# A change to a kernel

A Trainium2 kernel in Tile. Each change is traced through the code before it is run; then its result is given, and at the end why.

## The inputs

From the reference program:

~~~python
D_MODEL = 1024
BATCH = 1
SEQ = 1024
DEPTH = 2
PLE_DIM = 256
N_EVEN = (DEPTH + 1) // 2
N_ODD = DEPTH // 2
S5_WIDTH = D_MODEL // 2
S5_GROUP = 16
S5_GROUPS = S5_WIDTH // S5_GROUP
S5_STATE = 64
SB_HEAD_DIM = 64
SB_HEADS = (D_MODEL // 2) // SB_HEAD_DIM
SB_WIDTH = SB_HEADS * SB_HEAD_DIM
MIX_WIDTH = S5_WIDTH + SB_WIDTH
IN_WIDTH = S5_WIDTH + 3 * SB_WIDTH
Q_BLOCK = 128
POOL_WINDOWS = (2, 4, 8, 16)
POOL_GROUP = D_MODEL // len(POOL_WINDOWS)
D_FF = 4 * D_MODEL
EPS = 1e-6
DT_MIN = 1e-3
DT_MAX = 1e-1
kernel_name = "hybrid_s5_stickbreak_pool_trunk"
_first_inputs = setup_inputs
_narrow_inputs = setup_inputs
~~~

The reference program's inputs, by name, type and shape:

~~~text
x: float32 [1, 1024, 1024]
p: float32 [2, 1, 1024, 256]
ln_mix_even: float32 [1, 1024]
w_in_even: float32 [1, 1024, 2048]
s5_lambda_re: float32 [1, 32, 64]
s5_lambda_im: float32 [1, 32, 64]
s5_log_dt: float32 [1, 32]
s5_b_re: float32 [1, 32, 64, 16]
s5_b_im: float32 [1, 32, 64, 16]
s5_c_re: float32 [1, 32, 16, 64]
s5_c_im: float32 [1, 32, 16, 64]
s5_d: float32 [1, 512]
s5_w_glu: float32 [1, 512, 512]
sb_q_gain: float32 [1, 64]
sb_k_gain: float32 [1, 64]
w_out_even: float32 [1, 1024, 1024]
ln_mix_odd: float32 [1, 1024]
pool_w: float32 [1, 4, 256, 256]
pool_scale: float32 [1, 1024]
ln_mlp: float32 [2, 1024]
w_mlp_up: float32 [2, 1024, 4096]
w_mlp_down: float32 [2, 4096, 1024]
ln_ple: float32 [2, 1024]
w_ple_gate: float32 [2, 1024, 1024]
w_ple_up: float32 [2, 256, 1024]
~~~

## The kernel

This version passes the check below. Parts that the changes do not touch are left out, as marked.

~~~python
import math
from contextlib import ExitStack
import numpy as np
import concourse.bass as bass
import concourse.tile as tile
from concourse import mybir
from concourse.masks import make_identity
F32 = mybir.dt.float32
F32R = mybir.dt.float32r
BF16 = mybir.dt.bfloat16
I32 = mybir.dt.int32
AF = mybir.ActivationFunctionType
ALU = mybir.AluOpType
PSUM = bass.MemoryType.PSUM
P = 128
SEQ = 1024
HT = 512
# ... lines 18 to 25 left out
CST, CST_N = {}, 0
for _n, _w in (("ident", 128), ("sel", 32), ("selT", 128), ("mask", 128), ("corr", 64)):
# ... lines 28 to 30 left out
G_EVEN, G_ODD, G_POOL, G_MLP, G_PLE = 0, 8, 16, (24, 32), (40, 48)
class Kern:
    def __init__(self, ctx, tc, A):
# ... lines 34 to 40 stand in the diff
        if bufs is None:
            bufs = self.bufs.get(tag, 1)
# ... lines 43 to 48 stand in the diff
    def const(self, shape, name, dt=F32):
        return self.sb.tile(shape, dt, tag="c_" + name, name=name, bufs=1)
    def consts(self):
        nc, A, v = self.nc, self.A, self.nc.vector
# ... lines 53 to 55 left out
        self.ident, self.sel, self.selT = cut["ident"], cut["sel"], cut["selT"]
# ... lines 57 to 63 left out
        v.tensor_copy(out=self.identb, in_=cut["ident"])
        v.tensor_copy(out=self.maskb, in_=cut["mask"])
        self.qg = self.const([P, 2], "qg")
# ... lines 67 to 73 stand in the diff
        ap = b[0][0:shape[0], b[1]:b[1] + n]
        b[1] += n
        if dt != F32:
            ap = ap.bitcast(dt)
        if len(shape) > 2:
            names = "abcd"[:len(shape) - 1]
            ap = ap.rearrange(f"p ({' '.join(names)}) -> p {' '.join(names)}", **dict(zip(names, shape[1:])))
# ... lines 81 to 85 left out
    def exp_small(self, x, out):
# ... lines 87 to 91 left out
        v.tensor_scalar(out=k, in0=r, scalar1=1.0 / math.log(2.0), scalar2=MAGIC, op0=ALU.mult, op1=ALU.add)
        v.tensor_single_scalar(out=k, in_=k, scalar=-MAGIC, op=ALU.add)
        v.scalar_tensor_tensor(out=r, in0=k, scalar=-LN2_HI, in1=r, op0=ALU.mult, op1=ALU.add)
        v.scalar_tensor_tensor(out=r, in0=k, scalar=-LN2_LO, in1=r, op0=ALU.mult, op1=ALU.add)
        v.tensor_single_scalar(out=q, in_=r, scalar=1.0 / 5040, op=ALU.mult)
        for c in (720, 120, 24, 6, 2, 1):
            v.scalar_tensor_tensor(out=q, in0=q, scalar=1.0 / c, in1=r, op0=ALU.add, op1=ALU.mult)
        v.scalar_tensor_tensor(out=q, in0=q, scalar=1.0, in1=m, op0=ALU.add, op1=ALU.mult)
        v.tensor_single_scalar(out=k, in_=k, scalar=127.0, op=ALU.add)
# ... lines 101 to 103 left out
    def sincos_small(self, x, s, c):
        v = self.nc.vector
        k, r, r2, ps, pc, m, m1 = (self.s5_small(f"sc{i}") for i in range(7))
        ki = self.s5_small("sci").bitcast(I32)
        kj = self.s5_small("scj").bitcast(I32)
        v.tensor_scalar(out=k, in0=x, scalar1=2.0 / math.pi, scalar2=MAGIC, op0=ALU.mult, op1=ALU.add)
        v.tensor_single_scalar(out=k, in_=k, scalar=-MAGIC, op=ALU.add)
        for i, p in enumerate((PIO2_1, PIO2_2, PIO2_3)):
            v.scalar_tensor_tensor(out=r, in0=k, scalar=-p, in1=x if i == 0 else r, op0=ALU.mult, op1=ALU.add)
        v.tensor_tensor(out=r2, in0=r, in1=r, op=ALU.mult)
        v.tensor_single_scalar(out=ps, in_=r2, scalar=1.0 / 362880, op=ALU.mult)
        for a in (-1.0 / 5040, 1.0 / 120, -1.0 / 6):
            v.scalar_tensor_tensor(out=ps, in0=ps, scalar=a, in1=r2, op0=ALU.add, op1=ALU.mult)
        v.scalar_tensor_tensor(out=ps, in0=ps, scalar=1.0, in1=r, op0=ALU.add, op1=ALU.mult)
        v.tensor_single_scalar(out=pc, in_=r2, scalar=-1.0 / 3628800, op=ALU.mult)
        for a in (1.0 / 40320, -1.0 / 720, 1.0 / 24, -0.5):
            v.scalar_tensor_tensor(out=pc, in0=pc, scalar=a, in1=r2, op0=ALU.add, op1=ALU.mult)
        v.tensor_single_scalar(out=pc, in_=pc, scalar=1.0, op=ALU.add)
# ... lines 122 to 124 left out
        v.tensor_scalar(out=m1, in0=m, scalar1=-1.0, scalar2=1.0, op0=ALU.mult, op1=ALU.add)
# ... lines 126 to 137 left out
    def s5_params(self):
        nc, A = self.nc, self.A
# ... lines 140 to 152 left out
        S = self.s5_small
# ... lines 154 to 159 left out
        AR2 = self.s5t([P, 16, 2, 9])
        AI2 = self.s5t([P, 16, 2, 9])
# ... lines 162 to 179 left out
        v.tensor_tensor(out=fi, in0=t0, in1=t1, op=ALU.subtract)
# ... lines 181 to 183 left out
        for n in (1, 2, 4):
            br_ = AR[:, :, n:n + 1].to_broadcast([P, 16, n])
            bi_ = AI[:, :, n:n + 1].to_broadcast([P, 16, n])
            xr, xi = AR[:, :, 1:n + 1], AI[:, :, 1:n + 1]
            yr, yi = AR[:, :, n + 1:2 * n + 1], AI[:, :, n + 1:2 * n + 1]
            tt = tp[:, :, 0:n]
            mu(yr, xr, br_)
            mu(tt, xi, bi_)
            v.tensor_tensor(out=yr, in0=yr, in1=tt, op=ALU.subtract)
            mu(yi, xr, bi_)
            mu(tt, xi, br_)
            v.tensor_tensor(out=yi, in0=yi, in1=tt, op=ALU.add)
        g.tensor_copy(out=AR2[:, :, 1, :], in_=AR)
        g.tensor_copy(out=AI2[:, :, 1, :], in_=AI)
        self.mag8 = S("mag8")
# ... lines 199 to 203 left out
        for lv in range(9):
            yr, yi = S(f"rr{lv}"), S(f"ri{lv}")
            mu(yr, xr, xr)
            mu(t0, xi, xi)
            v.tensor_tensor(out=yr, in0=yr, in1=t0, op=ALU.subtract)
            v.scalar_tensor_tensor(out=yi, in0=xr, scalar=2.0, in1=xi, op0=ALU.mult, op1=ALU.mult)
            if lv >= 2:
                mu(t0, yr, yr)
                mu(t1, yi, yi)
                v.tensor_tensor(out=t0, in0=t0, in1=t1, op=ALU.add)
                v.tensor_scalar(out=t0, in0=t0, scalar1=-0.5, scalar2=1.5, op0=ALU.mult, op1=ALU.add)
                mu(yr, yr, t0)
                mu(yi, yi, t0)
                self.rot.append((yr, yi))
            xr, xi = yr, yi
        B2 = self.s5t([P, 16, 2, 16])
        tb = self.t([P, 16, 16], "t2", name="tb")
        fr_ = fr.unsqueeze(2).to_broadcast([P, 16, 16])
        fi_ = fi.unsqueeze(2).to_broadcast([P, 16, 16])
        mu(B2[:, :, 0, :], bre, fr_)
        mu(tb, bim, fi_)
        v.tensor_tensor(out=B2[:, :, 0, :], in0=B2[:, :, 0, :], in1=tb, op=ALU.subtract)
        mu(B2[:, :, 1, :], bim, fr_)
        mu(tb, bre, fi_)
        v.tensor_tensor(out=B2[:, :, 1, :], in0=B2[:, :, 1, :], in1=tb, op=ALU.add)
        self.AR2, self.AI2, self.B2 = AR2, AI2, B2
        self.turned = [self.s5t([P, 4, 2, 16]) for _ in range(3)]
        self.cmask = self.s5t([P, P])
        g.memset(self.cmask, 1.0)
# ... lines 233 to 239 stand in the diff
        ms = slice(4 * gt, 4 * gt + 4)
        for lv in range(7):
            n = 1 << lv
            er, ei = (x[:, ms].unsqueeze(2).to_broadcast([P, 4, n]) for x in self.rot[lv])
            xr, xi = co[:, :, 0:n], si[:, :, 0:n]
            yr, yi = co[:, :, n:2 * n], si[:, :, n:2 * n]
            tt = self.t([P, 2, 4, 64], "t2", name="tt")
            ta, tb = tt[:, 0, :, 0:n], tt[:, 1, :, 0:n]
            g.tensor_tensor(out=yr, in0=xr, in1=er, op=ALU.mult)
            g.tensor_tensor(out=ta, in0=xi, in1=ei, op=ALU.mult)
            g.tensor_tensor(out=yi, in0=xr, in1=ei, op=ALU.mult)
            g.tensor_tensor(out=tb, in0=xi, in1=er, op=ALU.mult)
# ... lines 252 to 261 stand in the diff
        neg = lambda o, i: g.tensor_single_scalar(out=o, in_=i, scalar=-1.0, op=ALU.mult)
        g.tensor_copy(out=BS[:, :, 1, :], in_=B2[:, :, 0, :])
        neg(BS[:, :, 0, :], B2[:, :, 1, :])
        g.tensor_copy(out=C2[:, :, 0, :], in_=cre)
# ... lines 266 to 285 stand in the diff
                    nc.tensor.matmul(pk[0:16, m], self.B2[rows, 4 * gt + m, ri, :],
                                     ca[rows, 2 * m + ri].rearrange("p j h -> p (j h)"),
                                     start=(ri == 0), stop=(ri == 1))
            nc.scalar.copy(out=kt[:, g2::2], in_=pk[0:16])
        k0 = kt[:, :, 0:16]
        dI = self.t([16, 8, 16], "t2", name="dI")
# ... lines 292 to 343 stand in the diff
        S = []
        for ri in range(2):
            a, b = t("ra"), t("rb")
            tt(v, a, V[ri], co, ALU.mult)
            tt(v, b, V[1 - ri], si, ALU.mult)
            tt(v, a, a, b, ALU.add if ri == 0 else ALU.subtract)
# ... lines 350 to 366 stand in the diff
                nc.tensor.matmul(py[:, m], U[:, gl], M[:, gl], start=True, stop=False)
                for ri in range(2):
                    nc.tensor.matmul(py[:, m], X[rows, ri, m, :],
                                     ca[rows, 2 * m + ri].rearrange("p j h -> p (j h)"),
# ... lines 371 to 381 stand in the diff
            nc.scalar.copy(out=hi, in_=src)
        else:
# ... lines 384 to 393 stand in the diff
        raw = self.t([P, 1024], tags[0], name="wr")
        hi, lo = (self.t([P, 1024], tags[1], F32R, name="w") for _ in range(2))
        self.nc.sync.dma_start(out=raw, in_=src)
        self.split(raw, hi, lo, hi_eng, self.wlo)
        return tuple(t.rearrange("p (k n) -> p k n", k=K) for t in (hi, lo))
    def gemm(self, ps, w, m, x):
        K = len(x)
        cs = slice(m * P, (m + 1) * P)
        for k in range(K):
            (wh, wl), (xh, xl) = (w[0][:, k, cs], w[1][:, k, cs]), x[k]
            for i, (a, b) in enumerate(((wh, xh), (wl, xh), (wh, xl))):
                self.nc.tensor.matmul(ps, a, b, start=(k == 0 and i == 0), stop=(k == K - 1 and i == 2))
    def gemm_wide(self, ps, w, x):
        for k in range(8):
            xh, xl = x[k]
            for i in range(3):
                for p, (wh, wl) in zip(ps, w):
                    a, b = ((wh, xh), (wl, xh), (wh, xl))[i]
                    self.nc.tensor.matmul(p, a[:, k], b, start=(k == 0 and i == 0), stop=(k == 7 and i == 2))
    def norm_add(self, hf, x, add_eng):
        nc = self.nc
        if self.acc[hf] is None:
            self.acc[hf] = self.t([P, HT], "t2", name="acc")
            nc.scalar.activation(out=self.acc[hf], in_=x, func=AF.Square)
        else:
            sq = self.t([P, HT], "t2", name="sq")
            nc.scalar.activation(out=sq, in_=x, func=AF.Square)
            e = nc.vector if add_eng == "v" else nc.gpsimd
            e.tensor_tensor(out=self.acc[hf], in0=self.acc[hf], in1=sq, op=ALU.add)
    def rsqrt(self, ps, n, out):
        nc, v = self.nc, self.nc.vector
        a = self.t([P, HT], "t2", name="ra")
        nc.scalar.activation(out=a, in_=ps, func=AF.Ln, bias=self.eps, scale=1.0 / n)
        nc.scalar.activation(out=out, in_=a, func=AF.Exp, scale=-0.5)
        nc.scalar.activation(out=a, in_=out, func=AF.Square)
        v.scalar_tensor_tensor(out=a, in0=ps, scalar=n * EPS, in1=a, op0=ALU.add, op1=ALU.mult)
# ... lines 430 to 436 stand in the diff
    def order(self, ins, after):
        if after is not None:
            self.tc.add_manual_dep(ins.ins, after.ins.name, mybir.DependencyInfo(
                mybir.DependencyClass.NoSync, mybir.DependencyReason.DATA), reason="order")
    def gained(self, x, gcol, hi, lo):
# ... lines 442 to 450 stand in the diff
        x = []
        for k in range(0, 8, 2):
            t = self.u([P, 2, HT], "x")
            self.order(self.nc.sync.dma_start(out=t, in_=self.A["x"][hf][:, k:k + 2, :]), after)
            x += [t[:, 0, :], t[:, 1, :]]
        return x
    def proj_u(self):
# ... lines 458 to 461 left out
        x = [[self.u([P, 2, HT], "x") for _ in range(4)] for hf in range(2)]
        load = lambda hf, k: nc.sync.dma_start(out=x[hf][k], in_=self.A["x"][hf][:, 2 * k:2 * k + 2, :])
        w = []
        for k in range(4):
            load(0, k)
            if k < 2:
                w.append(self.wload(self.A["w_in"][k], 8))
            for i in range(2):
                self.final(0, 2 * k + i, x[0][k][:, i, :], G_EVEN, "g")
        for j in (2, 3):
            w.append(self.wload(self.A["w_in"][j], 8))
# ... lines 473 to 479 stand in the diff
        for j in range(4):
            self.put_u(0, j, ps[j])
        for k in range(8):
            self.final(1, k, x[1][k // 2][:, k % 2, :], G_EVEN)
        for j in range(4):
            ps = self.p([P, HT], "mm")
            self.gemm(ps, w[j], 0, self.xg[1])
# ... lines 487 to 500 stand in the diff
                                     in0=sp(ps), in1=sp(self.r[hf]), op=ALU.mult)
    def qk_dst(self, which, hf, j):
        return (self.k if which else self.q)[hf][j // 2][:, j % 2, :]
# ... lines 504 to 510 stand in the diff
        nc.scalar.activation(out=sq, in_=d, func=AF.Square)
        nc.tensor.matmul(self.st[32 * j:32 * j + 32], self.sel, sq, start=True, stop=True)
        if j == 3:
# ... lines 514 to 520 stand in the diff
    def put_v(self, hf, j, ps):
# ... lines 522 to 548 stand in the diff
                    if last:
                        nc.tensor.matmul(pz[:, b1 - b0 - P:b1 - b0], self.identb, self.maskb, start=False, stop=True)
                    nc.scalar.copy(out=zs[:, n * N + b0:n * N + b1], in_=pz[:, 0:b1 - b0])
            v.tensor_single_scalar(out=na.bitcast(I32), in_=zs.bitcast(I32), scalar=-2147483648, op=ALU.bitwise_or)
            v.tensor_single_scalar(out=rz, in_=zs, scalar=0.0, op=ALU.max)
            nc.scalar.activation(out=na, in_=na, func=AF.Exp)
            nc.scalar.activation(out=na, in_=na, func=AF.Ln, bias=1.0)
# ... lines 556 to 576 stand in the diff
                    nc.scalar.copy(out=wT[:, k0 * P:k1 * P], in_=pt[:, 0:(k1 - k0) * P])
                else:
                    v.tensor_copy(out=wT[:, k0 * P:k1 * P], in_=pt[:, 0:(k1 - k0) * P])
            for n, o in enumerate(hs):
                head = 2 * pair + o
                for kb in range(nk):
                    self.last_pe = nc.tensor.matmul(self.avp[64 * o:64 * o + 64, i * P:(i + 1) * P],
                                                    self.v[kb // 2][:, kb % 2, head * 64:head * 64 + 64],
# ... lines 585 to 594 stand in the diff
                yield
            if n >= ahead:
                back(units[n - ahead])
                yield
    def glu(self):
        nc = self.nc
        with self.tc.high_priority():
            for k in range(4):
                self.last_act = nc.scalar.activation(out=self.Y[k], in_=self.Y[k], func=AF.Gelu_apprx_tanh)
                self.order(self.last_act, self.last_y)
            self.preload()
        yield
        w = [self.wload(self.A["w_glu"][i], 4) for i in range(2)]
        sp = lambda x: x.rearrange("p (t c) -> p t c", t=8)
        z = [self.u([P, 8, P], "z") for _ in range(4)]
        for hf in range(2):
            cs = slice(64 * hf, 64 * hf + 64)
            Yp = self.act(4, "Yp")
            for k in range(4):
                self.split(self.Y[k][:, :, cs], *(sp(x) for x in Yp[k]))
            for m in range(4):
                ps = self.p([P, HT], "mm")
                self.gemm(ps, w[m // 2], m % 2, Yp)
                copied = nc.scalar.copy(out=z[m][:, :, cs], in_=sp(ps))
                yield
        with self.tc.high_priority():
            for m in range(4):
                self.last_act = nc.scalar.activation(out=z[m], in_=z[m], func=AF.Sigmoid)
                self.order(self.last_act, copied)
            self.preload()
# ... lines 625 to 653 stand in the diff
                if self.r[hf] is None:
                    self.norm_end(hf)
                hi, lo = hid[hf][m]
                t = self.t([P, HT], "t2", name="relu")
                v.scalar_tensor_tensor(out=t, in0=ps, scalar=0.0, in1=self.r[hf], op0=ALU.max, op1=ALU.mult)
# ... lines 659 to 666 stand in the diff
                self.gemm(ps, dn[m // 2], m % 2, hid[hf])
# ... lines 668 to 673 stand in the diff
    def ple_setup(self, i, hf):
        raw = self.t([P, 2, HT], "wr", name="pt")
        self.nc.sync.dma_start(out=raw, in_=self.A["p"][i, hf])
        hi, lo = self.u([P, 2, HT], "pth", F32R), self.u([P, 2, HT], "ptl", F32R)
        self.split(raw, hi, lo)
        return [(hi[:, k, :], lo[:, k, :]) for k in range(2)]
    def ple(self, i, halves, h):
        nc, v = self.nc, self.nc.vector
        pt = {hf: self.ple_setup(i, hf) for hf in halves}
        x = {hf: self.xg[hf] for hf in halves}
        for n in range(2):
            wu = self.wload(self.A["w_pu"][i, n], 2)
            for m in range(4):
                w = self.wload(self.A["w_gate"][i, 4 * n + m], 8)
                for hf in halves:
                    hk = h[hf][4 * n + m]
                    ps = self.p([P, HT], "mm")
                    self.gemm(ps, w, 0, x[hf])
# ... lines 692 to 698 stand in the diff
                    self.last_act = nc.scalar.activation(out=sg, in_=sg, func=AF.Sigmoid)
                    v.tensor_tensor(out=sg, in0=sg, in1=pu, op=ALU.mult)
                    v.tensor_tensor(out=hk, in0=hk, in1=sg, op=ALU.add)
# ... lines 702 to 708 stand in the diff
    def pool(self, hf, h):
        nc, v = self.nc, self.nc.vector
        xg = self.xg[hf]
        self.preload()
        for m in range(8):
            gi = m // 2
            w = 2 << gi
            ps = self.p([P, HT], "mm")
            if m % 4 == 0:
                pw = self.wload(self.A["pool_w"][m // 4], 4)
            wt = [t[:, 2 * (gi % 2):2 * (gi % 2) + 2] for t in pw]
            self.gemm(ps, wt, m % 2, xg[2 * gi:2 * gi + 2])
            if m == 0:
                self.norm_end(hf)
            z = self.t([P, 16 + HT], "t2", name="pz")
            if hf == 0:
                nc.gpsimd.memset(z[:, 0:16], 0.0)
            else:
                nc.scalar.copy(out=z[:, 0:16], in_=self.halo[:, m, :])
            v.tensor_tensor(out=z[:, 16:], in0=ps, in1=self.r[hf], op=ALU.mult)
            if hf == 0:
                nc.scalar.copy(out=self.halo[:, m, :], in_=z[:, HT:])
            cur, d = z, 1
            for lv in range(gi + 1):
                nx = self.t([P, 16 + HT], "t2", name="win")
                v.tensor_tensor(out=nx[:, 2 * d - 1:], in0=cur[:, 2 * d - 1:], in1=cur[:, d - 1:16 + HT - d], op=ALU.add)
# ... lines 735 to 737 left out
            v.scalar_tensor_tensor(out=cur[:, 16:], in0=cur[:, 16:], scalar=1.0 / w, in1=z[:, 16:],
                                   op0=ALU.mult, op1=ALU.subtract)
            v.scalar_tensor_tensor(out=h[m], in0=cur[:, 16:], scalar=self.gain[:, G_POOL + m:G_POOL + m + 1], in1=h[m],
                                   op0=ALU.mult, op1=ALU.add)
            self.final(hf, m, h[m], G_MLP[1])
            yield
        self.r[hf] = None
    def preload(self):
        load = lambda: self.nc.scalar.preload_act_table_set("natural_log_exp_and_others")
        if self.last_act is None:
            return load()
        with self.tc.issue_after(self.last_act.ins):
            load()
    def build(self):
        nc, v = self.nc, self.nc.vector
        self.acc, self.av, self.pair_end, self.last_act = {}, {}, {}, None
        self.xg, self.r = [None, None], [None, None]
        self.wlo = "v"
        self.preload()
# ... lines 757 to 794 stand in the diff
            run(self.mlp(0, f, (0, 1), h))
        self.halo = self.const([P, 8, 16], "halo")
        run(self.ple(0, (0,), h))
        ple_b = self.ple(0, (1,), h)
# ... lines 799 to 805 stand in the diff
        run(self.mlp(1, 1, (0,), h))
        run(self.mlp(1, 0, (1,), h))
        run(self.mlp(1, 1, (1,), h))
# ... lines 809 to 814 stand in the diff
def run(gen):
    for _ in gen:
        pass
def weaving(main, bg, rate):
    due = 0.0
    for at in main:
        due += rate
        while due >= 1.0:
            next(bg, None)
            due -= 1.0
        yield at
def weave(main, bg, rate):
    run(weaving(main, bg, rate))
def _layout(inp):
    f = {k: np.asarray(a) for k, a in inp.items()}
    c = np.ascontiguousarray
    col = lambda a: a.reshape(-1, P).T
    A = {}
    def cols(w, n):
        k = w.shape[0] // P
        return c(w.reshape(k, P, -1, n).transpose(2, 1, 0, 3).reshape(-1, P, k * n))
    A["x"] = c(f["x"][0].T.reshape(8, P, 2, HT).transpose(2, 1, 0, 3))
# ... lines 837 to 843 stand in the diff
    A["w_pu"] = np.stack([cols(w, 512) for w in f["w_ple_up"]])
    A["pool_w"] = c(f["pool_w"][0].reshape(2, 2, 2, P, 256).transpose(0, 3, 1, 2, 4).reshape(2, P, 1024))
    st = lambda a: a.reshape(16, 2, 64, -1).transpose(1, 2, 0, 3).reshape(P, -1)
    ld = np.broadcast_to(f["s5_log_dt"][0][:, None], (32, 64))
    A["s5par"] = c(np.concatenate([st(f["s5_lambda_re"][0]), st(f["s5_lambda_im"][0]), st(ld)], 1))
    A["s5b"] = c(np.stack([st(f["s5_b_re"][0]), st(f["s5_b_im"][0])], 1).reshape(P, 2, 16, 16))
    A["s5c"] = c(np.stack([st(f[n][0].transpose(0, 2, 1)) for n in ("s5_c_re", "s5_c_im")], 1).reshape(P, 2, 16, 16))
    A["d16"] = c(f["s5_d"][0].reshape(32, 16).T)
    two = lambda a: np.concatenate([a, a])[:, None]
    A["gain"] = c(np.concatenate(
        [col(f["ln_mix_even"][0]), col(f["ln_mix_odd"][0]), col(f["pool_scale"][0]), col(f["ln_mlp"][0]), col(f["ln_mlp"][1]),
         col(f["ln_ple"][0]), col(f["ln_ple"][1]), two(f["sb_q_gain"][0]), two(f["sb_k_gain"][0])], 1))
    cst = np.zeros((P, CST_N), np.float32)
    put = lambda n, a: cst.__setitem__((slice(None), slice(CST[n][0], CST[n][0] + CST[n][1])), a)
    i = np.arange(P)
    put("ident", np.eye(P))
    sel = np.zeros((P, 32))
    sel[i, i // 64] = 1
    put("sel", sel)
    selT = np.zeros((P, P))
    for j in range(4):
        selT[32 * j + i // 64, i] = 1
    put("selT", selT)
    put("mask", np.where(i[None, :] < i[:, None], 0.0, NEG))
    corr = np.ones((4, 16))
    for g in range(4):
        w = 2 << g
        corr[g, :w] = w / (np.arange(w) + 1.0)
    put("corr", np.broadcast_to(corr.reshape(1, 64), (P, 64)))
    A["cst"] = cst
    return A
def kernel(**inputs):
    import concourse.bacc as _bacc
    from concourse.bass_utils import run_bass_kernel_spmd as _run
    nc = _bacc.Bacc("TRN2", target_bir_lowering=False, num_devices=1)
    arrays, A = {}, {}
    for name, a in _layout(inputs).items():
        arrays["in_" + name] = a
        A[name] = nc.dram_tensor("in_" + name, a.shape, mybir.dt.from_np(a.dtype), kind="ExternalInput").ap()
    A["out"] = nc.dram_tensor("out_h", (8, P, SEQ), F32, kind="ExternalOutput").ap()
# ... lines 884 to 887 left out
    got = np.asarray(r.results[0]["out_h"])
    return np.ascontiguousarray(got.reshape(1024, SEQ).T)[None]
~~~

## The check

Each version is built for the chip and then run in the instruction-level simulator with its race detector on. The run must end, and the outputs must be finite and agree with the reference within bounds. A version can fail by a data race, a semaphore race, a deadlock, NaN or inf, wrong values, a read of memory that it has not written, or a refusal by the build. The simulator fills memory that was never written with NaN and refuses most reads of bytes that still belong to an earlier tile. Tile gives a tile its slot at its first write; tiles of one tag take their slots in the order in which the code first writes them, while other ready work may be reordered; a deadlock over slots is found when the kernel is built.

## Change 1, to the kernel above

~~~diff
--- before.py
+++ after.py
@@ -34,7 +34,7 @@
         self.tc, self.nc, self.A = tc, tc.nc, A
         self.sb = ctx.enter_context(tc.tile_pool(name="sb", bufs=1))
         self.ps = ctx.enter_context(tc.tile_pool(name="ps", bufs=1, space=PSUM))
-        self.bufs = dict(t2=7, u=36, r0=1, r1=1, wr=2, wh=8, mm=2, b1=6)
+        self.bufs = dict(t2=7, u=28, at=8, r0=1, r1=1, wr=2, wh=8, mm=2, z=2, b=2, av=1, st=1)
         self.n = 0
     def t(self, shape, tag, dt=F32, name=None, bufs=None):
         self.n += 1
@@ -43,6 +43,8 @@
         return self.sb.tile(shape, dt, tag=tag, name=f"{name or tag}_{self.n}", bufs=bufs)
     def u(self, shape, name, dt=F32):
         return self.t(shape, "u", dt, name)
+    def a(self, shape, name, dt=F32):
+        return self.t(shape, "at", dt, name)
     def p(self, shape, tag, dt=F32):
         self.n += 1
         return self.ps.tile(shape, dt, tag=tag, name=f"{tag}_{self.n}", bufs=self.bufs[tag])
@@ -67,7 +69,7 @@
         v.tensor_single_scalar(out=self.qg[:, 0:1], in_=self.gain[:, 56:57], scalar=0.125, op=ALU.mult)
         v.tensor_copy(out=self.qg[:, 1:2], in_=self.gain[:, 57:58])
     def s5_block(self):
-        self.blk = [[self.u([P, 1024], "s5blk"), 0] for _ in range(4)]
+        self.blk = [[self.t([P, 1024], "wh", name="s5blk"), 0] for _ in range(4)]
     def s5t(self, shape, dt=F32):
         n = int(np.prod(shape[1:]))
         b = next(b for b in self.blk if b[1] + n <= 1024)
@@ -233,7 +235,7 @@
         g.memset(self.cmask[:, 0:1], 0.0)
     def s5_tables(self, gt):
         g = self.nc.gpsimd
-        tab = self.u([P, 2, 4, P], "tab")
+        tab = self.a([P, 2, 4, P], "tab")
         co, si = tab[:, 0], tab[:, 1]
         g.memset(co[:, :, 0:1], 1.0)
         g.memset(si[:, :, 0:1], 0.0)
@@ -252,10 +254,23 @@
             g.tensor_tensor(out=yr, in0=yr, in1=ta, op=ALU.subtract)
             g.tensor_tensor(out=yi, in0=yi, in1=tb, op=ALU.add)
         return tab
-    def s5_products(self, gt):
+    def s5_prod(self, gt, x, xs, j0, name, e):
+        ms = slice(4 * gt, 4 * gt + 4)
+        out = self.a([P, 8, 8, 16], name)
+        for lo in (0, 4):
+            sl = slice(lo, lo + 4)
+            tmp = self.t([P, 4, 8, 16], "t2", name=name + "t")
+            wide = lambda t: t.rearrange("p m r h -> p (m r) h")[:, sl].unsqueeze(2).to_broadcast([P, 4, 8, 16])
+            pw = lambda t: t[:, ms, :, j0:j0 + 8].rearrange("p m r j -> p (m r) j")[:, sl].unsqueeze(3).to_broadcast([P, 4, 8, 16])
+            e.tensor_tensor(out=out[:, sl], in0=wide(x), in1=pw(self.AR2), op=ALU.mult)
+            e.tensor_tensor(out=tmp, in0=wide(xs), in1=pw(self.AI2), op=ALU.mult)
+            e.tensor_tensor(out=out[:, sl], in0=out[:, sl], in1=tmp, op=ALU.add)
+        return out
+    def s5_pass(self, gt):
         nc = self.nc
         v, g = nc.vector, nc.gpsimd
         ms = slice(4 * gt, 4 * gt + 4)
+        Y = self.Y[gt]
         B2 = self.B2[:, ms]
         BS, C2, CS = self.turned
         cre, cim = self.cc[:, 0, ms], self.cc[:, 1, ms]
@@ -266,20 +281,13 @@
         neg(C2[:, :, 1, :], cim)
         neg(CS[:, :, 0, :], cim)
         neg(CS[:, :, 1, :], cre)
-        def prod(x, xs, j0, name, e):
-            out = self.u([P, 8, 8, 16], name)
-            tmp = self.u([P, 8, 8, 16], name + "t")
-            X = x.rearrange("p m r h -> p (m r) h").unsqueeze(2).to_broadcast([P, 8, 8, 16])
-            XS = xs.rearrange("p m r h -> p (m r) h").unsqueeze(2).to_broadcast([P, 8, 8, 16])
-            pw = lambda t: t[:, ms, :, j0:j0 + 8].rearrange("p m r j -> p (m r) j").unsqueeze(3).to_broadcast([P, 8, 8, 16])
-            e.tensor_tensor(out=out, in0=X, in1=pw(self.AR2), op=ALU.mult)
-            e.tensor_tensor(out=tmp, in0=XS, in1=pw(self.AI2), op=ALU.mult)
-            e.tensor_tensor(out=out, in0=out, in1=tmp, op=ALU.add)
-            return out
-        ca = prod(C2, CS, 0, "ca", g)
-        kt = self.u([16, 8, P], "kt")
+        ca = self.s5_prod(gt, C2, CS, 0, "ca", g)
+        vs = self.s5_prod(gt, B2, BS, 1, "vs", v)
+        yield
+        tab = self.s5_tables(gt)
+        kt = self.a([16, 8, P], "kt")
         for g2 in range(2):
-            pk = self.p([P, 4, P], "b1")
+            pk = self.p([P, 4, P], "z")
             rows = slice(64 * g2, 64 * g2 + 64)
             for m in range(4):
                 for ri in range(2):
@@ -292,52 +300,48 @@
         v.tensor_tensor(out=dI, in0=self.ident[0:16, 0:16].unsqueeze(1).to_broadcast([16, 8, 16]),
                         in1=self.d16[:, 8 * gt:8 * gt + 8].unsqueeze(2).to_broadcast([16, 8, 16]), op=ALU.mult)
         v.tensor_tensor(out=k0, in0=k0, in1=dI, op=ALU.add)
-        M = self.u([P, 8, P], "M")
+        M = self.a([P, 8, P], "M")
         g.memset(M, 0.0)
         for s in range(8):
             r = 7 - s
             nc.sync.dma_start(out=M[16 * r:16 * r + 16, :, 16 * s:P], in_=kt[:, :, 0:P - 16 * s])
-        vs = prod(B2, BS, 1, "vs", v)
-        VT = self.u([P, 8, P], "VT")
+        yield
+        VT = self.a([P, 8, P], "VT")
         for hb in range(2):
-            pt = self.p([P, 4, P], "b1")
+            pt = self.p([P, 4, P], "z")
             for i in range(4):
                 nc.tensor.transpose(pt[:, i], vs[:, 4 * hb + i].rearrange("p r h -> p (r h)"), self.ident)
             nc.scalar.copy(out=VT[:, 4 * hb:4 * hb + 4], in_=pt)
-        return ca, M, VT
-    def s5_turn_u(self, us):
-        nc = self.nc
-        uT = self.u([P, 8, 8, 16], "uT")
+        yield
+        uT = self.a([P, 8, 8, 16], "uT")
         for hb in range(2):
-            pt = self.p([P, 4, P], "b1")
+            pt = self.p([P, 4, P], "z")
             for i in range(4):
-                nc.tensor.transpose(pt[:, i], us[:, 4 * hb + i, :], self.ident)
+                nc.tensor.transpose(pt[:, i], Y[:, 4 * hb + i, :], self.ident)
             r1 = 7 - 4 * hb
             dst = uT[:, :, r1 - 3:r1 + 1, :][:, :, ::-1, :].rearrange("p g r h -> p r g h")
             nc.scalar.copy(out=dst, in_=pt.rearrange("p r (g h) -> p r g h", h=16))
-        U = self.u([P, 8, P], "U")
+        yield
+        U = self.a([P, 8, P], "U")
         for hb in range(2):
-            pt = self.p([P, 4, P], "b1")
+            pt = self.p([P, 4, P], "z")
             for i in range(4):
                 nc.tensor.transpose(pt[:, i], uT[:, 4 * hb + i].rearrange("p r h -> p (r h)"), self.ident)
             nc.scalar.copy(out=U[:, 4 * hb:4 * hb + 4], in_=pt)
-        return U
-    def s5_pass(self, gt, U, ca, M, VT, tab, Y):
-        nc = self.nc
-        v, g = nc.vector, nc.gpsimd
-        ms = slice(4 * gt, 4 * gt + 4)
+        yield
         co, si = tab[:, 0], tab[:, 1]
         mg = self.t([P, 4, P], "t2", name="mg")
         g.tensor_tensor(out=mg, in0=self.cmask.unsqueeze(1).to_broadcast([P, 4, P]),
                         in1=self.mag8[:, ms].unsqueeze(2).to_broadcast([P, 4, P]), op=ALU.mult)
         V = []
         for ri in range(2):
-            pv = self.p([P, 4, P], "b1")
+            pv = self.p([P, 4, P], "z")
             for gl in range(8):
                 m, g2 = gl // 2, gl % 2
                 nc.tensor.matmul(pv[64 * g2:64 * g2 + 64, m], VT[:, 2 * m + ri, 64 * g2:64 * g2 + 64], U[:, gl],
                                  start=True, stop=True)
             V.append(pv)
+        yield
         t = lambda nm: self.t([P, 4, P], "t2", name=nm)
         fl = lambda x: x.rearrange("p m c -> p (m c)")
         tt = lambda e, o, a, b, op: e.tensor_tensor(out=o, in0=a, in1=b, op=op)
@@ -350,17 +354,19 @@
             s = t("rs")
             v.tensor_tensor_scan(out=fl(s), data0=fl(mg), data1=fl(a), initial=0.0, op0=ALU.mult, op1=ALU.add)
             S.append(s)
-        X = self.u([P, 2, 4, P], "X")
+            yield
+        X = self.a([P, 2, 4, P], "X")
         g.memset(X[:, :, :, 0:1], 0.0)
         n = P - 1
         for ri in range(2):
             o, b = X[:, ri, :, 1:], t("rb")[:, :, 0:n]
             tt(v, o, S[ri][:, :, 0:n], co[:, :, 0:n], ALU.mult)
-            tt(v, b, S[1 - ri][:, :, 0:n], si[:, :, 0:n], ALU.mult)
+            tt(g, b, S[1 - ri][:, :, 0:n], si[:, :, 0:n], ALU.mult)
             tt(v, o, o, b, ALU.subtract if ri == 0 else ALU.add)
-        yT = self.u([P, 8, 8, 16], "yT")
+            yield
+        yT = self.a([P, 8, 8, 16], "yT")
         for g2 in range(2):
-            py = self.p([P, 4, P], "b1")
+            py = self.p([P, 4, P], "z")
             rows = slice(64 * g2, 64 * g2 + 64)
             for m in range(4):
                 gl = 2 * m + g2
@@ -371,11 +377,13 @@
                                      start=False, stop=(ri == 1))
             nc.scalar.copy(out=yT[:, :, g2::2, :].rearrange("p t g h -> p g t h"),
                            in_=py.rearrange("p g (t h) -> p g t h", h=16))
+        yield
         for hb in range(2):
-            pt = self.p([P, 4, P], "b1")
+            pt = self.p([P, 4, P], "z")
             for i in range(4):
                 nc.tensor.transpose(pt[:, i], yT[:, 4 * hb + i].rearrange("p g h -> p (g h)"), self.ident)
             self.last_y = nc.scalar.copy(out=Y[:, 4 * hb:4 * hb + 4, :], in_=pt)
+        yield
     def split(self, src, hi, lo, hi_eng="a", lo_eng="v"):
         nc = self.nc
         if hi_eng == "a":
@@ -384,10 +392,10 @@
             nc.vector.tensor_copy(out=hi, in_=src)
         e = nc.vector if lo_eng == "v" else nc.gpsimd
         e.tensor_tensor(out=lo, in0=src, in1=hi.bitcast(F32), op=ALU.subtract)
-    def act(self, K, name):
+    def act(self, K, name, tag="u"):
         out = []
         for k in range(0, K, 2):
-            hi, lo = self.u([P, 2, HT], name + "h", F32R), self.u([P, 2, HT], name + "l", F32R)
+            hi, lo = (self.t([P, 2, HT], tag, F32R, name + e) for e in "hl")
             out += [(hi[:, i, :], lo[:, i, :]) for i in range(2)]
         return out
     def wload(self, src, K, tags=("wr", "wh"), hi_eng="a"):
@@ -430,7 +438,7 @@
         v.tensor_scalar(out=a, in0=a, scalar1=-0.5 / n, scalar2=1.5, op0=ALU.mult, op1=ALU.add)
         v.tensor_tensor(out=out, in0=out, in1=a, op=ALU.mult)
     def norm_end(self, hf):
-        ps = self.p([P, HT], "b1")
+        ps = self.p([P, HT], "st")
         self.nc.tensor.matmul(ps, self.ones, self.acc[hf], start=True, stop=True)
         self.r[hf] = self.t([P, HT], f"r{hf}")
         self.rsqrt(ps, 1024.0, self.r[hf])
@@ -442,9 +450,9 @@
         g = self.gain[:, gcol:gcol + 1]
         self.nc.scalar.activation(out=hi, in_=x, func=AF.Copy, scale=g)
         self.nc.vector.scalar_tensor_tensor(out=lo, in0=x, scalar=g, in1=hi.bitcast(F32), op0=ALU.mult, op1=ALU.subtract)
-    def final(self, hf, k, x, gcol, add_eng="v"):
+    def final(self, hf, k, x, gcol, add_eng="v", tag="u"):
         if k == 0:
-            self.acc[hf], self.xg[hf] = None, self.act(8, "xg")
+            self.acc[hf], self.xg[hf] = None, self.act(8, "xg", tag)
         self.gained(x, gcol + k, *self.xg[hf][k])
         self.norm_add(hf, x, add_eng)
     def load_x(self, hf, after=None):
@@ -473,7 +481,7 @@
         self.consts()
         for k in range(4):
             load(1, k)
-        ps = [self.p([P, HT], "b1") for _ in range(4)]
+        ps = [self.p([P, HT], tag) for tag in "zzbb"]
         self.gemm_wide(ps[0:2], w[0:2], self.xg[0])
         self.norm_end(0)
         self.gemm_wide(ps[2:4], w[2:4], self.xg[0])
@@ -487,14 +495,16 @@
             if j == 0:
                 self.norm_end(1)
             self.put_u(1, j, ps)
-    def proj(self, halves, m0, put):
-        w = [self.wload(self.A["w_in"][m0 + j], 8) for j in range(4)]
-        for hf in halves:
-            for j in range(4):
-                ps = self.p([P, HT], "mm")
-                self.gemm(ps, w[j], 0, self.xg[hf])
-                put(hf, j, ps)
-                yield
+    def proj(self, hf, m0, put):
+        load = lambda j: self.wload(self.A["w_in"][m0 + j], 8)
+        w = [load(0), load(1)]
+        for j in range(4):
+            ps = self.p([P, HT], "mm")
+            self.gemm(ps, w[j], 0, self.xg[hf])
+            put(hf, j, ps)
+            if j < 2:
+                w.append(load(j + 2))
+            yield
     def put_u(self, hf, j, ps):
         sp = lambda x: x.rearrange("p (c t) -> p c t", t=8)
         self.nc.vector.tensor_tensor(out=self.Y[j][:, :, 64 * hf:64 * hf + 64].rearrange("p t c -> p c t"),
@@ -504,7 +514,7 @@
     def put_qk(self, which, hf, j, ps):
         nc, v = self.nc, self.nc.vector
         if j == 0:
-            self.st = self.p([P, HT], "b1")
+            self.st = self.p([P, HT], "st")
         sq = self.t([P, HT], "t2", name="sq")
         d = self.qk_dst(which, hf, j)
         v.tensor_tensor(out=d, in0=ps, in1=self.r[hf], op=ALU.mult)
@@ -514,7 +524,7 @@
             r = self.t([P, HT], "t2", name="rq")
             self.rsqrt(self.st, 64.0, r)
             for i in range(4):
-                pb = self.p([P, HT], "b1")
+                pb = self.p([P, HT], "b")
                 nc.tensor.matmul(pb, self.selT[32 * i:32 * i + 2], r[32 * i:32 * i + 2], start=True, stop=True)
                 d = self.qk_dst(which, hf, i)
                 v.scalar_tensor_tensor(out=d, in0=d, scalar=self.qg[:, which:which + 1], in1=pb, op0=ALU.mult, op1=ALU.mult)
@@ -522,27 +532,27 @@
         nc = self.nc
         t = self.t([P, HT], "t2", name="vT")
         nc.vector.tensor_tensor(out=t, in0=ps, in1=self.r[hf], op=ALU.mult)
-        pt = self.p([P, 4, P], "b1")
+        pt = self.p([P, 4, P], "b")
         for i in range(4):
             nc.tensor.transpose(pt[:, i], t[:, i * P:(i + 1) * P], self.ident)
         for i in range(2):
             nc.scalar.copy(out=self.v[2 * hf + i][:, :, j * P:(j + 1) * P], in_=pt[:, 2 * i:2 * i + 2])
-    def attention(self, hf):
+    def attention(self):
         nc, v = self.nc, self.nc.vector
-        self.av[hf] = []
-        heads = ((0, 1),) if hf == 0 else ((0,), (1,))
-        units = [(pair, i, hs) for pair in range(4) for i in range(4) for hs in heads]
+        self.av = [[], []]
+        units = [(hf, pair, i, hs) for hf in range(2) for pair in range(4) for i in range(4)
+                 for hs in (((0, 1),), ((0,), (1,)))[hf]]
         state = {}
         def front(unit):
-            pair, i, hs = unit
+            hf, pair, i, hs = unit
             nk = 4 * hf + i + 1
             N = nk * P
-            zs, na, rz = (self.u([P, SEQ], nm)[:, 0:len(hs) * N] for nm in ("zs", "na", "rz"))
+            zs, na, rz = (self.a([P, SEQ], nm)[:, 0:len(hs) * N] for nm in ("zs", "na", "rz"))
             for n, o in enumerate(hs):
                 rows = slice(64 * o, 64 * o + 64)
                 for b0 in range(0, N, HT):
                     b1 = min(N, b0 + HT)
-                    pz = self.p([P, HT], "b1")
+                    pz = self.p([P, HT], "z")
                     last = b1 == N
                     nc.tensor.matmul(pz[:, 0:b1 - b0], self.q[hf][pair // 2][rows, pair % 2, i * P:(i + 1) * P],
                                      self.k[b0 // HT][pair // 2][rows, pair % 2, 0:b1 - b0], start=True, stop=not last)
@@ -556,21 +566,21 @@
             for n in range(len(hs)):
                 rev = slice((n + 1) * N - 1, n * N - 1 if n else None, -1)
                 v.tensor_tensor_scan(out=rz[:, rev], data0=na[:, rev], data1=rz[:, rev], initial=0.0, op0=ALU.add, op1=ALU.add)
-            v.tensor_tensor(out=zs, in0=zs, in1=rz, op=ALU.subtract)
+            nc.gpsimd.tensor_tensor(out=zs, in0=zs, in1=rz, op=ALU.subtract)
             nc.scalar.activation(out=zs, in_=zs, func=AF.Exp)
             state[unit] = zs, na
         def back(unit):
-            pair, i, hs = unit
+            hf, pair, i, hs = unit
             nk = 4 * hf + i + 1
             if i == 0 and hs[0] == 0:
-                self.avp = self.p([P, HT], "b1")
+                self.avp = self.p([P, HT], "av")
                 if pair % 2 == 0:
-                    self.avs = self.u([P, 2, HT], "av")
+                    self.av[hf] += self.act(2, "av")
             zs, wT = state.pop(unit)
             n_all = len(hs) * nk
             for k0 in range(0, n_all, 4):
                 k1 = min(n_all, k0 + 4)
-                pt = self.p([P, HT], "b1")
+                pt = self.p([P, HT], "b")
                 for kb in range(k0, k1):
                     nc.tensor.transpose(pt[:, (kb - k0) * P:(kb - k0 + 1) * P], zs[:, kb * P:(kb + 1) * P], self.ident)
                 if k0 == 0:
@@ -585,10 +595,8 @@
                                                     wT[:, (n * nk + kb) * P:(n * nk + kb + 1) * P],
                                                     start=(kb == 0), stop=(kb == nk - 1))
             if i == 3 and hs[-1] == 1:
-                nc.scalar.copy(out=self.avs[:, pair % 2, :], in_=self.avp)
-                self.av[hf].append(self.avs[:, pair % 2, :])
-                self.pair_end[hf, pair] = self.last_pe
-        ahead = 3 if hf else 2
+                self.split(self.avp, *self.av[hf][pair])
+        ahead = 3
         for n in range(len(units) + ahead):
             if n < len(units):
                 front(units[n])
@@ -625,29 +633,31 @@
         for m in range(4):
             nc.vector.tensor_tensor(out=self.Y[m], in0=self.Y[m], in1=z[m], op=ALU.mult)
         yield
-    def mixed(self, hf):
-        mix = self.act(8, "mix")
+    def out_s5(self, hf, h):
+        mix = self.act(4, "mix")
         for m in range(4):
             nat = lambda x: x.rearrange("p (c t) -> p t c", t=8)
             self.split(self.Y[m][:, :, 64 * hf:64 * hf + 64], *(nat(x) for x in mix[m]))
-        for m in range(4):
-            self.split(self.av[hf][m], *mix[4 + m])
-        return mix
-    def w_out(self, hf, mix, h):
+        yield from self.w_out(0, hf, mix, h)
+    def w_out(self, part, hf, mix, h):
         for n in range(8):
-            w = self.wload(self.A["w_out"][n], 8)
+            if n % 2 == 0:
+                w = self.wload(self.A["w_out"][4 * part + n // 2], 4)
             ps = self.p([P, HT], "mm")
-            self.gemm(ps, w, 0, mix)
+            self.gemm(ps, w, n % 2, mix)
             self.nc.vector.tensor_tensor(out=h[n], in0=h[n], in1=ps, op=ALU.add)
-            self.final(hf, n, h[n], G_MLP[0])
+            if part == 1:
+                self.final(hf, n, h[n], G_MLP[0])
             yield
-    def mlp(self, i, f, halves, h):
+    def mlp(self, i, f, halves, h, tag="at"):
         nc, v = self.nc, self.nc.vector
-        up = [self.wload(self.A["w_up"][i, 4 * f + m], 8) for m in range(4)]
+        load = lambda m: self.wload(self.A["w_up"][i, 4 * f + m], 8)
+        n_up = 2 if tag == "wh" else 4
+        up = [load(m) for m in range(n_up)]
         hid = {}
         for hf in halves:
             x = self.xg[hf]
-            hid[hf] = self.act(4, "hid")
+            hid[hf] = self.act(4, "hid", tag)
             for m in range(4):
                 ps = self.p([P, HT], "mm")
                 self.gemm(ps, up[m], 0, x)
@@ -659,8 +669,11 @@
                 nc.scalar.activation(out=hi, in_=t, func=AF.Square)
                 nc.scalar.activation(out=t, in_=t, func=AF.Square)
                 nc.gpsimd.tensor_tensor(out=lo, in0=t, in1=hi.bitcast(F32), op=ALU.subtract)
+                if m + n_up < 4:
+                    up.append(load(m + n_up))
                 yield
-        dn = [self.wload(self.A["w_down"][i, 4 * f + n], 4) for n in range(4)]
+        load = lambda m: self.wload(self.A["w_down"][i, 4 * f + m], 4)
+        dn = [load(m) for m in range(n_up)]
         for hf in halves:
             for m in range(8):
                 ps = self.p([P, HT], "mm")
@@ -668,6 +681,8 @@
                 v.tensor_tensor(out=h[hf][m], in0=h[hf][m], in1=ps, op=ALU.add)
                 if f == 7:
                     self.final(hf, m, h[hf][m], G_PLE[i])
+                if m % 2 and m // 2 + n_up < 4:
+                    dn.append(load(m // 2 + n_up))
                 yield
             if f == 7:
                 self.r[hf] = None
@@ -692,7 +707,7 @@
                     if self.r[hf] is None:
                         self.preload()
                         self.norm_end(hf)
-                    pu = self.p([P, HT], "b1")
+                    pu = self.p([P, HT], "z")
                     self.gemm(pu, wu, m, pt[hf])
                     sg = self.t([P, HT], "t2", name="sg")
                     v.tensor_tensor(out=sg, in0=ps, in1=self.r[hf], op=ALU.mult)
@@ -702,7 +717,7 @@
                     if i == 1:
                         nc.sync.dma_start(out=self.A["out"][4 * n + m, :, hf * HT:(hf + 1) * HT], in_=hk)
                     else:
-                        self.final(hf, 4 * n + m, hk, G_ODD)
+                        self.final(hf, 4 * n + m, hk, G_ODD, tag="at")
                     yield
         for hf in halves:
             self.r[hf] = None
@@ -757,38 +772,32 @@
         self.Y = [self.u([P, 8, P], "Y") for _ in range(4)]
         self.proj_u()
         self.s5_params()
-        def s5_all():
-            for gt in range(4):
-                tab = self.s5_tables(gt)
-                pr = self.s5_products(gt)
-                yield
-                U = self.s5_turn_u(self.Y[gt])
-                self.s5_pass(gt, U, *pr, tab, self.Y[gt])
-                yield
-            yield from self.glu()
-        s5 = s5_all()
+        s5 = chain(*(self.s5_pass(gt) for gt in range(4)))
         self.k, self.q, self.v = [[], []], [[], []], []
         def kvq(hf):
             self.k[hf] = [self.u([P, 2, HT], "k") for _ in range(2)]
-            yield from self.proj((hf,), 8, lambda *a: self.put_qk(1, *a))
+            yield from self.proj(hf, 8, lambda *a: self.put_qk(1, *a))
             self.v += [self.u([P, 2, HT], "v") for _ in range(2)]
-            yield from self.proj((hf,), 12, self.put_v)
+            yield from self.proj(hf, 12, self.put_v)
             self.q[hf] = [self.u([P, 2, HT], "q") for _ in range(2)]
-            yield from self.proj((hf,), 4, lambda *a: self.put_qk(0, *a))
-        weave(kvq(0), s5, 0.5)
-        attA = self.attention(0)
-        weave(weaving(kvq(1), s5, 0.25), attA, 2.5)
-        weave(attA, s5, 0.5)
+            yield from self.proj(hf, 4, lambda *a: self.put_qk(0, *a))
+        att = self.attention()
+        h = [None, None]
+        kv = chain(kvq(0), kvq(1))
+        weave(steps(kv, 16), s5, 2.6)
         run(s5)
+        weave(kv, att, 3)
         self.r = [None, None]
+        weave(self.glu(), att, 1.5)
         self.wlo = "g"
-        attB = self.attention(1)
-        h = [self.load_x(0), None]
-        weave(self.w_out(0, self.mixed(0), h[0]), attB, 4)
-        run(attB)
-        run(self.mlp(0, 0, (0,), h))
-        h[1] = self.load_x(1, self.last_pe)
-        run(self.w_out(1, self.mixed(1), h[1]))
+        for hf in range(2):
+            h[hf] = self.load_x(hf)
+            weave(self.out_s5(hf, h[hf]), att, 1.5)
+        weave(self.w_out(1, 0, self.av[0], h[0]), att, 3)
+        solo = self.mlp(0, 0, (0,), h, "wh")
+        weave(solo, att, 4)
+        run(att)
+        run(self.w_out(1, 1, self.av[1], h[1]))
         run(self.mlp(0, 1, (0, 1), h))
         run(self.mlp(0, 0, (1,), h))
         for f in range(2, 8):
@@ -799,7 +808,7 @@
         run(steps(ple_b, 2))
         run(self.pool(0, h[0]))
         run(ple_b)
-        solo = self.mlp(1, 0, (0,), h)
+        solo = self.mlp(1, 0, (0,), h, "u")
         run(steps(solo, 4))
         run(self.pool(1, h[1]))
         run(solo)
@@ -809,6 +818,9 @@
         for f in range(2, 8):
             run(self.mlp(1, f, (0, 1), h))
         run(self.ple(1, (0, 1), h))
+def chain(*gens):
+    for gen in gens:
+        yield from gen
 def steps(gen, n):
     for _ in range(n):
         yield next(gen)
@@ -837,7 +849,7 @@
     A["p"] = c(f["p"][:, 0].transpose(0, 2, 1).reshape(2, 2, P, 2, HT).transpose(0, 3, 2, 1, 4))
     A["w_in"] = cols(f["w_in_even"][0], 128)
     A["w_glu"] = cols(f["s5_w_glu"][0], 256)
-    A["w_out"] = cols(f["w_out_even"][0], 128)
+    A["w_out"] = np.concatenate([cols(w, 256) for w in f["w_out_even"][0].reshape(2, 512, 1024)])
     A["w_up"] = np.stack([cols(w, 128) for w in f["w_mlp_up"]])
     A["w_down"] = np.stack([np.concatenate([cols(b, 256) for b in w.reshape(8, 512, 1024)]) for w in f["w_mlp_down"]])
     A["w_gate"] = np.stack([cols(w, 128) for w in f["w_ple_gate"]])
~~~

### Trace

1. The hunks, in diff order.
   - `self.bufs`: `u` 36→28, new `at` 8. PSUM `b1` 6 becomes `z` 2, `b` 2, `av` 1, `st` 1, with `mm` 2. A helper `a()` is added.
   - `s5_block`: four blocks move to `wh`.
   - `tab` moves to `at`. `s5_prod` is split into two halves with `t2` temporaries.
   - `s5_pass` becomes one generator with buffers in `at` and banks in `z`. One multiply moves to `g`.
   - `act` and `final` gain a tag. `norm_end` and `put_qk` use `st`; their broadcasts and `put_v` use `b`.
   - `proj` streams its weights.
   - `attention` spans both halves with `ahead = 3`. Its tiles come from `at`, one subtract goes to GpSimd, and `avp` is split into `av[hf]`.
   - `mixed` becomes `out_s5`; `w_out` gets parts. `mlp` has `n_up` and a tag. `ple` writes `xg` into `at`.
   - `build` is rewoven; `chain` is new; the `w_out` layout is cut in two.

2. Space. `u`+`at` is 28+8 = 36 slots of 4 KiB, the old 36. A `wh` slot was already 4 KiB (`[P, 1024]`). The new `t2` tile `[P, 4, 8, 16]` is 2 KiB, below the existing `[P, 16 + HT]`. PSUM: 2+2+2+1+1 = 8 banks.

3. Engines. `nc.gpsimd.tensor_tensor(out=zs, ...)` and `tt(g, b, S[1 - ri]..., si...)` touch SBUF only; the tiles read from PSUM, `V[ri]`, stay on `v`. `self.split(self.avp, ...)` uses scalar copy and the default `lo_eng="v"`, with one PSUM input. Legal.

4. Do indices in `s5_prod` hold? `(m r)` gives 8 rows, `sl` takes 4. `pw` yields `[P,4,8]`, unsqueezed at 3, against `wide` `[P,4,1,16]`. `AR2` strides 18 and 9 merge. Both halves of `out` are written.

5. `at` in `s5_pass`. First writes run ca, vs, tab, kt, M, VT, uT, U, X, yT. Eight are live at U. X needs one: kt is done after the M DMAs, vs after VT. yT takes another. The next pass needs only dead slots. The two `pv` banks fill `z`, but their readers come before `py`, and attention has not started because `run(s5)` precedes it.

6. `wh` during s5. In `proj_u` all eight slots hold weights; the blocks are first written later and take slots as `w[j]` dies. `proj` holds 3 block slots plus `load(0), load(1)` = 4. `load(2)` follows gemm 0, whose slot then frees. In solo `mlp` with tag `"wh"`: hid 4 + up 4 = 8, with m=0 loading 2, m=1 loading 3. `dn` starts 2, m=1 adds dn[2], m=3 adds dn[3], each before its first use at m=4 and m=6.

7. `proj_u` in `u`: x 8 + xg 16 + Y 4 = 28, exactly full. Then kvq(0): 16+4+6 = 26. Half 1: xg 8 + Y 4 + kqv 12 = 24, plus 2 for `av`.

8. Does attention reach half 1 before `self.q[1]` exists? `kv` has 24 steps; 16 are run, leaving 8, at rate 3 = 24 attention steps. Iteration n≥3 has its front at step 2n-2, so unit 16 is at step 30. All of q, k, v exist at trace time by then.

9. `at` in attention. At front n, units n-3..n-1 hold zs and na: 6. zs and na make 8, `rz` would be the ninth. It waits on back(n-3), which is written after front n. Is that a cycle? back(n-3) takes only `b` and `av` banks and reads finished zs, wT; it allocates no `at` tile. It is ready work, so `rz` gets its slot.

10. `u` through `glu`: at most Y 4 + kqv 12 + av[0] 4 + z 4 + Yp 4 = 28. The second Yp follows the death of the first. glu yields 1+8+1 = 10, giving 15 steps: 39. `out_s5(0)`: Y 4 + 10 + av 4 + h 4 + mix 4 = 26. Twelve steps reach 51, which is back(23), the first write of av[1]: 28.

11. `out_s5(1)`: mix[0] dead gives 24, h[1] 4 makes 28, and mix[1] wants more. Who frees a slot? Front(31), at step 60, is the last reader of k[0][0], k[1][0] and q[1][0]. It needs fronts 27..31 and backs 24..28. Those backs take no `u` tile, since av[1] for pairs 0 and 1 was first written at back(23); the bank `av` was freed by that split. So they can run ahead. Three slots free; mix needs two for m=0,1, after which Y[0] and Y[1] die and supply m=2,3. No cycle, although the schedule must look past blocked splits.

12. `w_out(1, 0)`, from step 63: k 2 + q 1 + v 4 + h 8 + av[0] 4 + av[1] 2 = 21. xg pairs at n=0,2,4 make 27; n=6 would be 29. av[0] dies after gemm n=7, which needs only `mm` and weights, not xg. Released, the count is 25, then av[1]'s second pair at back(39) makes 27. Later `w_out(1,1)`: h 8 + av 4 + xg 16 = 28.

13. ple into `at`. xg[0] takes all 8; `ple_b`'s first two steps want slots for xg[1]. Only `gained` is blocked. `pool(0)` reads the old `xg`, captured before `final` rebinds it, and frees pairs as it goes. Its own output goes to `u`: 8+8+2+8 = 26. Solo mlp with `"u"`: h 8 + xg 8 + hid 4 + pool(1)'s xg 8 = 28. Final ple: 8+16+4 = 28.

14. `st` is one bank: `put_qk` holds it from j=0 to j=3, and no `norm_end` is written inside that span.

15. Values. `w_out` rows 0-511 are part 0 (s5), 512-1023 part 1; `4 * part + n // 2` with column half `n % 2` matches `cols(w, 256)`. `self.av[hf] += self.act(2)` makes index `pair` valid, and back(15), step 35, completes av[0] before its use. h receives both parts before `final`. In `avp` each group ends before the next start in its quadrants, so cleared bits (the Trainium skill's page "PSUM — Partial Sum Buffer": a start clears the bank's bits, not data) harm nothing.

16. Weighing. The riskiest place is the first write of mix[1] with `u` full; it closes through `pair // 2` in the `self.k` and `self.q` reads, whose tiles die at front(31) without needing `u`. The counts land on 28 repeatedly, which suggests a fit. The residual risk is a slot deadlock if look-ahead is short. The forecast is a pass.

Verdict before the run: it passes the check (chance of passing: 77 in 100).

### Result

The version passed the check.

## Why change 1 passed

A near version deadlocked:

~~~text
DeadlockException: Deadlock detected!
Tile tab_374_2231 (needed by I-2232, InstMemset from kernel.py::240) is waiting for a slot of tag 'at' of pool 'sb' (bufs=8); all of that tag's slots are held by ca_368_2213, na_340_2036, na_356_2136, na_361_2155, vs_371_2222, zs_339_2035, zs_355_2135, zs_360_2154.
Tile z_394_2329 (needed by I-2330, InstMatmult from kernel.py::557) is waiting for a slot of tag 'z' of pool 'ps' (bufs=2); all of that tag's slots are held by z_383_2284, z_384_2294.
Tile mm_468_2707 (needed by I-2708, InstMatmult from kernel.py::413) is waiting for a slot of tag 'mm' of pool 'ps' (bufs=2); all of that tag's slots are held by mm_396_2345, mm_456_2642.
[cut]
~~~

From that version to this one:

~~~diff
--- before.py
+++ after.py
@@ -673,5 +673,6 @@
                     up.append(load(m + n_up))
                 yield
-        dn = [self.wload(self.A["w_down"][i, 4 * f + n], 4) for n in range(4)]
+        load = lambda m: self.wload(self.A["w_down"][i, 4 * f + m], 4)
+        dn = [load(m) for m in range(n_up)]
         for hf in halves:
             for m in range(8):
@@ -681,4 +682,6 @@
                 if f == 7:
                     self.final(hf, m, h[hf][m], G_PLE[i])
+                if m % 2 and m // 2 + n_up < 4:
+                    dn.append(load(m // 2 + n_up))
                 yield
             if f == 7:
@@ -781,10 +784,9 @@
         att = self.attention()
         h = [None, None]
-        weave(kvq(0), s5, 2)
-        b = kvq(1)
-        weave(steps(b, 4), s5, 2)
-        weave(weaving(b, s5, 2), att, 2)
+        kv = chain(kvq(0), kvq(1))
+        weave(steps(kv, 16), s5, 2.6)
+        run(s5)
+        weave(kv, att, 3)
         self.r = [None, None]
-        run(s5)
         weave(self.glu(), att, 1.5)
         self.wlo = "g"
@@ -794,9 +796,7 @@
         weave(self.w_out(1, 0, self.av[0], h[0]), att, 3)
         solo = self.mlp(0, 0, (0,), h, "wh")
-        weave(steps(solo, 4), att, 4)
+        weave(solo, att, 4)
         run(att)
-        run(steps(solo, 4))
         run(self.w_out(1, 1, self.av[1], h[1]))
-        run(solo)
         run(self.mlp(0, 1, (0, 1), h))
         run(self.mlp(0, 0, (1,), h))
~~~

The place most likely to break is tag `at`, eight slots, which the s5 passes and attention now share. By the time U is written, one pass has first written ca, vs, tab, kt, M, VT, uT and U, of which only kt and vs have passed their last readers. Three attention units in flight hold six more (`zs` and `na` each). The two demands fit only one after the other.

In `build`, `weave(steps(kv, 16), s5, 2.6)` advances 41 of the 48 s5 steps. `run(s5)` then finishes the rest, and only afterwards does `weave(kv, att, 3)` write the first front.

The near version had `weave(weaving(b, s5, 2), att, 2)` with `run(s5)` later. Its message shows the mixture: `tab_374_2231` waits while `ca_368_2213`, `vs_371_2222`, three `zs` and three `na` hold all eight slots. `z_394_2329`, from the `kernel.py::557` matmul, also waits, on two z tiles numbered after tab. The rule is stated under "The check": tiles of one tag are first written in the order in which the code writes them.

Likely it queued in `b` behind the projection's next tile, whose input in `t2` stands behind s5 work; the message is cut.

On a chip. No chip run of this version is shown, and a pass in the simulator leaves that open.

The trace in hindsight. The forecast was right. Step 5 decided it: "attention has not started because `run(s5)` precedes it", which the order of the calls in `build` bears out. Its "Eight are live at U" is too high: eight tiles have been first written by then, but the last readers of kt (the M DMAs) and vs (the VT transposes) come before U, so six are live.

Step 9 is right that back(n-3) "allocates no `at` tile": `state[unit] = zs, na` is popped as `zs, wT`, so `wT` is the `na` tile, which back overwrites. It is false where it says that back "takes only `b` and `av` banks": the split that ends pairs 0 and 2 of each half also first-writes two `u` tiles of `av[hf]`.

Step 11 takes those `u` tiles into account. Its counts, 24, 28 and three slots freed at front(31), step 60, recount correctly, as do the 28s in steps 7, 12 and 13 and the 28 at back(23) in step 10.

The result settles the doubt over mix[1] with `u` full, for the build's scheduler.

To carry over. When a change lets two interleaved generators draw on one slot tag, add up the tiles both can hold at once and, if the sum exceeds the tag's slots, check that one generator is run to its end before the other's first write, or that a slot can come free without the waiting write.
